# Macaron transformer block: gated feed-forward, stick-breaking attention, gated feed-forward

A Trainium2 kernel in Tile, and a series of changes to it. Each change is traced through the code, then its result is given.

The fp32 operands are split, mostly by `split`, into a high and a low F32R part, and `mm3` sums three TensorE products per pair in PSUM. The two feed-forward halves, apart from `first_pair`, use seven block products in place of eight (`seven`, `SEVEN`) and keep their intermediates in DRAM tiles. Between them the attention runs over eight head pairs: `qkv` steps, scores, scans and value products are placed at times in `plan`, sorted, and traced in that order. ScalarE and VectorE evacuate PSUM, Pool scales keys and weights, and SP issues the DMAs. The scheduler derives the waits for data from traced reads and writes, gives a tile its slot at its first write, and frees a slot after the tile's last access; `marks` and `as_at` only give later code an earlier priority.

## The inputs

The reference program's inputs, by name, type and shape:

~~~text
x: float32 [1, 1024, 1024]
l0_ff1_norm: float32 [1024]
l0_ff1_w_in: float32 [1024, 5632]
l0_ff1_w_out: float32 [2816, 1024]
l0_mix_norm: float32 [1024]
l0_sb_w_qkv: float32 [1024, 3072]
l0_sb_q_norm: float32 [64]
l0_sb_k_norm: float32 [64]
l0_sb_w_o: float32 [1024, 1024]
l0_ff2_norm: float32 [1024]
l0_ff2_w_in: float32 [1024, 5632]
l0_ff2_w_out: float32 [2816, 1024]
l1_ff1_norm: float32 [1024]
l1_ff1_w_in: float32 [1024, 5632]
l1_ff1_w_out: float32 [2816, 1024]
l1_mix_norm: float32 [1024]
l1_lru_w_in: float32 [1024, 2048]
l1_lru_conv_w: float32 [4, 1024]
l1_lru_conv_b: float32 [1024]
l1_lru_w_r: float32 [16, 64, 64]
l1_lru_b_r: float32 [1024]
l1_lru_w_i: float32 [16, 64, 64]
l1_lru_b_i: float32 [1024]
l1_lru_lambda: float32 [1024]
l1_lru_w_o: float32 [1024, 1024]
l1_ff2_norm: float32 [1024]
l1_ff2_w_in: float32 [1024, 5632]
l1_ff2_w_out: float32 [2816, 1024]
~~~

## The kernel

This version passes the check below.

~~~python
from contextlib import ExitStack, contextmanager
from functools import partial
import concourse.bass as bass
import concourse.tile as tile
from concourse import mybir
from concourse._compat import with_exitstack
from concourse.masks import make_identity
F32 = mybir.dt.float32
F32R = mybir.dt.float32r
I32 = mybir.dt.int32
AF = mybir.ActivationFunctionType
ALU = mybir.AluOpType
AX = mybir.AxisListType
PSUM = bass.MemoryType.PSUM
P = 128
T = 1024
D = 1024
F = 2816
H = 16
DH = 64
NT = T // P
KD = D // P
NJ = F // P
NP = H // 2
EPS = 1e-6
NHALF = 512
ORDER = (4, 5, 6, 7, 0, 1, 2, 3)
BANKS = {"bz": 3, "bq": 2, "bt": 2, "bo": 1, "ka": 2, "kc": 2, "kb": 4, "ma": 4, "mb": 4}
ON_POOL = {"wo0", "wo1", "wo2", "wo3"}
PARTS = {"a": 10.0, "b": 14.0, "c": 21.0, "d": 16.0}
PAIR = sum(PARTS.values())
UNITS = {"a": (1, 1), "b": (0, 0), "c": (1, 0), "d": (0, 1)}
BEFORE = {"a": (0, 1), "b": (1, 1), "c": (0, 0), "d": (1, 0)}
FILLS = {"a": 4, "b": 6, "c": 8, "d": 6}
LOADS = (("c", 14.0), ("c", 15.0), ("d", 9.0), ("d", 10.0))
SHARES = (("b", 6.0), ("b", 11.0), ("c", 3.0), ("c", 9.0), ("c", 15.0), ("d", 1.5), ("d", 5.0), ("d", 8.5))
TURN, APPLY = 4.0, 2.3
RAW = 6
RH = 4
H_TILES = 8
U_TILES = 18
PLACES = (9, 10, 11, 12, 8, 13, 14, 15, 4, 5, 6, 7, 3, 0, 2, 1)
IN_TURN = ("ka", "kc", "kb", "ma", "mb")
CHUNK = 256
NQ = NJ // 2
CHUNKS = ((0, 1), (2, 3), (4, 5), (6, 7), (8, 9), (10,))
SEVEN = (
    (5, "ma", True, (((0, 0), -1), ((0, 1), 1))),
    (1, "mb", True, (((0, 0), 1), ((1, 1), 1))),
    (4, "ma", True, (((1, 0), 1),)),
    (3, "mb", True, (((0, 1), 1), ((1, 1), 1))),
    (7, "ma", False, (((0, 0), 1),)),
    (2, "mb", True, (((1, 0), 1), ((1, 1), -1))),
    (6, "ma", True, (((1, 1), 1),)),
)
EARLY_CHUNKS = 3
BY_BLOCK = 3
SOON = 40
ON_POOL_H = {2: (1,), 6: (1, 3, 5)}
W_OF = {
    1: ((0, 0), (1, 1), "add"), 2: ((0, 0),), 3: ((0, 1), (1, 1), "subtract"), 4: ((1, 0), (0, 0), "subtract"),
    5: ((1, 1),), 6: ((0, 0), (0, 1), "add"), 7: ((1, 0), (1, 1), "add"),
}
H_OF = {
    1: ((0, 0), (1, 1), "add"), 2: ((0, 1), (1, 1), "add"), 3: ((0, 0),), 4: ((1, 1),), 5: ((0, 0), (1, 0), "add"),
    6: ((0, 1), (0, 0), "subtract"), 7: ((1, 0), (1, 1), "subtract"),
}
SHARE = 7
EARLY = ("bq",)
ROUND = ("bq", "bt", "bq", "bt", "bo")
@with_exitstack
def macaron_kernel(ctx, tc, x, g1, w1_in, w1_out, gm, w_qkv, gq, gk, w_o, g2, w2_in, w2_out, out):
    nc = tc.nc
    act, dve, pool_e, pe, sp = nc.scalar, nc.vector, nc.gpsimd, nc.tensor, nc.sync
    cpool = ctx.enter_context(tc.tile_pool(name="cpool", bufs=1))
    dram = ctx.enter_context(tc.tile_pool(name="dram", bufs=1, space=bass.MemoryType.DRAM))
    turn = [0]
    place = {"u": 0, "rp": 0, "raw": 0, "rh": 0, "h": 0}
    def lane(name):
        return pool_e if name in ON_POOL else dve
    @contextmanager
    def pools(*names, side=None):
        with ExitStack() as s:
            yield {n: s.enter_context(tc.tile_pool(name=n, bufs=2, side=side, reuse_waits="tile")) for n in names}
    psum = []
    @contextmanager
    def banks(name):
        with tc.tile_pool(name=name, bufs=1, space=PSUM, reuse_waits="tile") as p:
            psum.append((p, {}))
            yield
            psum.pop()
    @contextmanager
    def as_at(mark):
        now = tc.cur_priority
        tc.cur_priority = mark
        yield
        tc.cur_priority = now
    @contextmanager
    def sooner(n):
        n = min(n, tc.cur_priority)
        tc.cur_priority -= n
        yield
        tc.cur_priority += n
    def bank(tag):
        p, used = psum[-1]
        if tag not in IN_TURN:
            return p.tile([P, NHALF], F32, name=tag, bufs=BANKS[tag])
        i = used[tag] = (used.get(tag, -1) + 1) % BANKS[tag]
        return p.tile([P, NHALF], F32, name=f"{tag}{i}", bufs=1)
    def any_bank(tags=ROUND):
        turn[0] += 1
        return bank(tags[turn[0] % len(tags)])
    below = cpool.tile([P, 16], F32, name="below")
    ident = cpool.tile([P, P], F32, name="ident")
    make_identity(nc, ident)
    xh = cpool.tile([P, KD, T], F32R, name="xh")
    xl = cpool.tile([P, KD, T], F32R, name="xl")
    above = cpool.tile([P, 112], F32, name="above")
    pool_e.memset(below, 0.0)
    pool_e.memset(above, 0.0)
    x_keep = [dram.tile([T, D], F32, name=f"x_keep{i}") for i in range(2)]
    o_keep = [dram.tile([NP * P, T], F32, name=f"o_keep{n}") for n in "hl"]
    def split(raw, hi, lo, engine=None):
        act.activation(hi, raw, AF.Copy)
        (engine or dve).tensor_tensor(lo, raw, hi.bitcast(F32), op=ALU.subtract)
    def rsqrt(pool, ss, inv_n, y=None):
        shape = list(ss.shape)
        a, u = (pool.tile(shape, F32, name=f"rs_{n}", bufs=2 if y is None else 1) for n in "au")
        if y is None:
            y = pool.tile(shape, F32, name="rs_y")
            dve.tensor_scalar(a, ss, inv_n, EPS, op0=ALU.mult, op1=ALU.add)
        else:
            act.activation(a, ss, AF.Copy, scale=inv_n, bias=EPS)
        dve.tensor_scalar(y.bitcast(I32), a.bitcast(I32), -0.5, -550020641.0, op0=ALU.mult, op1=ALU.add)
        for _ in range(3):
            dve.scalar_tensor_tensor(out=u, in0=y, scalar=0.5, in1=a, op0=ALU.mult, op1=ALU.mult)
            dve.tensor_tensor(u, u, y, op=ALU.mult)
            dve.scalar_tensor_tensor(out=y, in0=u, scalar=1.5, in1=y, op0=ALU.subtract, op1=ALU.mult)
        return y
    def load_gain(pl, g):
        t = pl["xs"].tile([P, D], F32, name="gain", bufs=1)
        sp.dma_start(t, g.broadcast_to([P, D]))
        return t
    HALVES = [slice(c * NHALF, (c + 1) * NHALF) for c in range(2)]
    def rows(tb):
        return slice(tb * P, (tb + 1) * P)
    def squares(pl, row, tbs, ss, halves=(0, 1)):
        for i, tb in enumerate(tbs):
            for h in halves:
                junk = pl["hs"].tile([P, NHALF], F32, name="hs", bufs=1)
                act.activation(junk, row(tb, h), AF.Square, accum_out=ss[:, i, h : h + 1])
    def norm(pl, row, tbs, gain, ss=None):
        n = len(tbs)
        if ss is None:
            ss = pl["xs"].tile([P, n, 2], F32, name="ss")
            squares(pl, row, tbs, ss)
        st = pl["xs"].tile([P, n], F32, name="st")
        dve.tensor_tensor(st, ss[:, :, 0], ss[:, :, 1], op=ALU.add)
        r = rsqrt(pl["xs"], st, 1.0 / D)
        turns = []
        for i, tb in enumerate(tbs):
            xs = pl["xs"].tile([P, D], F32, name="xs")
            for h in range(2):
                dve.scalar_tensor_tensor(
                    out=xs[:, HALVES[h]], in0=row(tb, h), scalar=r[:, i : i + 1], in1=gain[:, HALVES[h]],
                    op0=ALU.mult, op1=ALU.mult,
                )
            turns.append(partial(turned, xs, tb))
        return turns
    def turned(xs, tb, bk, tl=None):
        for d in range(2):
            tp = bank(bk)
            for k in range(4):
                pe.transpose(tp[:, k * P : (k + 1) * P], xs[:, (4 * d + k) * P : (4 * d + k + 1) * P], ident)
            dst = (slice(None), slice(4 * d, 4 * d + 4), slice(tb * P, (tb + 1) * P))
            tp = tp.rearrange("p (k c) -> p k c", c=P)
            split(tp, xh[dst], xl[dst])
            if tl is None:
                continue
            q = (slice(None), slice(None), slice(tb % 4 * P, (tb % 4 + 1) * P))
            t1, t2, t3, t4 = (t[q] for t in tl)
            if tb >= 4:
                act.activation(t4 if d else t1, tp, AF.Copy)
            elif d == 0:
                act.activation(t3, tp, AF.Copy)
                dve.tensor_tensor(t1, tp, t1, op=ALU.subtract)
            else:
                dve.tensor_tensor(t3, tp, t3, op=ALU.subtract)
                dve.tensor_tensor(t2, tp, t1, op=ALU.subtract)
                pool_e.tensor_tensor(t4, t4, t2, op=ALU.subtract)
    def mm3(dst, pairs, start=True, stop=True, onto=False):
        n = len(pairs)
        for i, ((ah, al), (bh, bl)) in enumerate(pairs):
            pe.matmul(dst, ah, bh, start=start and i == 0, stop=False, skip_group_check=onto)
            pe.matmul(dst, ah, bl, start=False, stop=False, skip_group_check=onto)
            pe.matmul(dst, al, bh, start=False, stop=stop and i == n - 1, skip_group_check=onto)
    def mixed(pl):
        return [pl[f"tl{i}"].tile([P, 4, NHALF], F32, name=f"tl{i}", bufs=1) for i in range(4)]
    def in_turn(pl, name, n, shape, dt):
        i = place[name] % n
        place[name] += 1
        return pl[f"{name}{i}"].tile(shape, dt, name=name, bufs=1)
    def raw_tile(pl):
        return in_turn(pl, "raw", RAW, [P, D], F32)
    def stream(pl, w_in, q, part):
        c0 = part * F + q * 2 * P
        halves = []
        for d in range(2):
            raw = raw_tile(pl).rearrange("p (k c) -> p k c", k=4)
            sp.dma_start(
                raw, w_in[d * NHALF : (d + 1) * NHALF, c0 : c0 + 2 * P].rearrange("(k p) c -> p k c", p=P)
            )
            halves.append(raw)
        return halves
    def columns(raw, j):
        return raw[:, :, j * P : (j + 1) * P]
    def operand_raw(pl, w_out, keep, m, c):
        qs = CHUNKS[c]
        n = len(qs)
        w_q = w_out.rearrange("(q j p) c -> p q j c", j=2, p=P)
        parts = []
        for j, h in W_OF[m][:2]:
            parts.append(raw_tile(pl).rearrange("p (q c) -> p q c", q=2)[:, :n])
            sp.dma_start(parts[-1], w_q[:, qs[0] : qs[0] + n, j, HALVES[h]])
        h = in_turn(pl, "rh", RH, [P, D], F32) if "rh0" in pl else raw_tile(pl)
        parts.append(h.rearrange("p (q c) -> p q c", q=2)[:, :n])
        sp.dma_start(parts[-1], keep[m][c])
        return parts
    def u_tile(pl):
        return in_turn(pl, "u", U_TILES, [P, 4, P], F32R)
    def small(pl, name):
        if name == "h":
            return in_turn(pl, "h", H_TILES, [P, NHALF], F32)
        return pl[name].tile([P, NHALF], F32, name=name, bufs={"s": 5, "sf": 4, "g": 5}[name])
    def unit(pl, src, engine):
        hi, lo = u_tile(pl), u_tile(pl)
        split(src, hi, lo, engine)
        return hi, lo
    T0, T1 = HALVES[1], HALVES[0]
    def first_pair(pl, raws, turns):
        place["u"] = place["h"] = 0
        us = {
            (j, part): [unit(pl, columns(raws[part][d], j), pool_e) for d in range(2)]
            for j in range(2)
            for part in range(2)
        }
        turns = list(turns)
        hb = {}
        for t, c in ((0, T0), (1, T1)):
            ps = {key: bank("ka" if key[1] == 0 else "kc") for key in us}
            for c0 in range(0, NHALF, CHUNK):
                cc = slice(c.start + c0, c.start + c0 + CHUNK)
                for key, w in us.items():
                    if key == (1, 1) and turns:
                        turns.pop(0)()
                    mm3(
                        ps[key][:, c0 : c0 + CHUNK],
                        [
                            ((w[k // 4][0][:, k % 4], w[k // 4][1][:, k % 4]), (xh[:, k, cc], xl[:, k, cc]))
                            for k in range(KD)
                        ],
                    )
            for j in range(2):
                h = small(pl, "h")
                g = pl[f"h{place['h'] + 3}"].tile([P, NHALF], F32, name="h", bufs=1)
                act.activation(g, ps[j, 0], AF.Silu)
                dve.tensor_tensor(h, ps[j, 1], g, op=ALU.mult)
                hb[j, t] = h
        return hb
    def ffn_in(pl, w_in, keep, tl, hb, right, last):
        def put(q, hb):
            c = next(i for i, qs in enumerate(CHUNKS) if q in qs)
            for m in (3, 4, 1, 2, 6, 5, 7):
                of = H_OF[m]
                src = hb[of[0]]
                if len(of) == 3:
                    src = small(pl, "h")
                    dve.tensor_tensor(src, hb[of[0]], hb[of[1]], op=getattr(ALU, of[2]))
                sp.dma_start(keep[m][c][:, q - CHUNKS[c][0], :], src)
        parts = []
        for i in (0, 1, 3):
            hi, lo = (pl[f"t{i}{n}"].tile([P, 4, NHALF], F32R, name=f"t{i}{n}", bufs=1) for n in "hl")
            for k in (slice(0, 2), slice(2, 4)):
                split(tl[i][:, k], hi[:, k], lo[:, k])
            parts.append([(hi[:, k], lo[:, k]) for k in range(4)])
        split(tl[2], xh[:, 0:4, T1], xl[:, 0:4, T1])
        right.close()
        def quarter(d, c):
            return [(xh[:, 4 * d + k, c], xl[:, 4 * d + k, c]) for k in range(4)]
        b11, b21, b22 = quarter(0, T0), quarter(1, T0), quarter(1, T1)
        t1, t2, t4 = parts
        t3 = quarter(0, T1)
        def prepare(raw):
            a11, a12, a21, a22 = (columns(raw[d], j) for j in range(2) for d in range(2))
            f = {}
            us = {}
            def mix(n, x, y, op):
                f[n] = small(pl, "sf").rearrange("p (k c) -> p k c", c=P)
                dve.tensor_tensor(f[n], x, y, op=op)
            us["a11"] = unit(pl, a11, pool_e)
            mix("s1", a21, a22, ALU.add)
            us["s1"] = unit(pl, f["s1"], pool_e)
            mix("s2", f["s1"], a11, ALU.subtract)
            us["a12"] = unit(pl, a12, pool_e)
            us["s2"] = unit(pl, f["s2"], pool_e)
            mix("s4", a12, f["s2"], ALU.subtract)
            us["s4"] = unit(pl, f["s4"], pool_e)
            mix("s3", a11, a21, ALU.subtract)
            us["s3"] = unit(pl, f["s3"], pool_e)
            us["a22"] = unit(pl, a22, pool_e)
            return us
        def product(b, w, xs, fresh):
            mm3(b, [((w[0][:, k], w[1][:, k]), xs[k]) for k in range(4)], start=fresh, onto=not fresh)
        def seven(us, result):
            def copy(b):
                s = small(pl, "s")
                act.activation(s, b, AF.Copy)
                return s
            def out(j, t, b, s):
                dve.tensor_tensor(result(j, t), b, s, op=ALU.add)
            a, c = bank("ka"), bank("kc")
            product(a, us["a11"], b11, True)
            s1 = copy(a)
            product(c, us["s1"], t1, True)
            s5 = copy(c)
            b = bank("kb")
            product(b, us["a12"], b21, True)
            out(0, 0, b, s1)
            product(a, us["s2"], t2, False)
            s2 = copy(a)
            product(c, us["s4"], b22, False)
            out(0, 1, c, s2)
            product(a, us["s3"], t3, False)
            s3 = copy(a)
            out(1, 1, a, s5)
            b = bank("kb")
            product(b, us["a22"], t4, True)
            out(1, 0, b, s3)
        more = ExitStack()
        pl = pl | more.enter_context(pools("sf", "s", "g", side="right"))
        before = hb
        for q in range(1, NQ):
            gs, hb = {}, {}
            def gate(j, t):
                gs[j, t] = small(pl, "g")
                return gs[j, t]
            def up(j, t):
                hb[j, t] = small(pl, "h")
                return hb[j, t]
            with sooner(SOON if q == 1 else 0):
                us = prepare(stream(pl, w_in, q, 0))
            seven(us, gate)
            if q == 1:
                put(0, before)
            for g in gs.values():
                act.activation(g, g, AF.Silu)
            us = prepare(stream(pl, w_in, q, 1))
            if q == NQ - 1:
                last()
            seven(us, up)
            for k, h in hb.items():
                pool_e.tensor_tensor(h, h, gs[k], op=ALU.mult)
            put(q, hb)
        more.close()
    def ffn_out(pl, w_out, keep, x_from, ahead, at):
        place["rp"] = 0
        x_sb = [pl[f"x{h}"].tile([P, NT, NHALF], F32, name=f"x{h}", bufs=1) for h in range(2)]
        def room(n):
            i = PLACES[place["rp"] % len(PLACES)]
            place["rp"] += 1
            return pl[f"rp{i}"].tile([P, 2, NHALF], F32R, name="rp", bufs=1)[:, :n]
        def operands(m, c):
            n = len(CHUNKS[c])
            *w, h = ahead.pop((m, c), None) or operand_raw(pl, w_out, keep, m, c)
            if len(w) == 2:
                dve.tensor_tensor(w[0], w[0], w[1], op=getattr(ALU, W_OF[m][2]))
            wh, wl, hh, hl = (room(n) for _ in range(4))
            split(w[0], wh, wl, pool_e)
            split(h, hh, hl, pool_e if c in ON_POOL_H.get(m, ()) else dve)
            return (wh, wl), (hh, hl)
        def load(th, h):
            for tb in range(4 * (1 - th), 4 * (1 - th) + 4):
                sp.dma_start(x_sb[h][:, tb, :], x_from[rows(tb), HALVES[h]])
        open_banks = {}
        loaded = set()
        for m, tag, fresh, goes in SEVEN:
            last = m == SEVEN[-1][0]
            if fresh:
                open_banks[tag] = [bank(tag) for _ in range(4)]
            bs = open_banks[tag]
            ops = [operands(m, c) for c in range(len(CHUNKS))]
            for (th, h), _ in goes:
                if (th, h) not in loaded:
                    load(th, h)
                    loaded.add((th, h))
            def add(ts, cs):
                for c in cs:
                    (wh, wl), (hh, hl) = ops[c]
                    for i, q in enumerate(CHUNKS[c]):
                        for t in ts:
                            s = slice(t * P, (t + 1) * P)
                            mm3(
                                bs[t], [((hh[:, i, s], hl[:, i, s]), (wh[:, i], wl[:, i]))],
                                fresh and q == 0, q == NQ - 1, not fresh,
                            )
            n = len(CHUNKS) - BY_BLOCK if last else len(CHUNKS)
            for c in range(n):
                add(range(4), [c])
                at(x_sb, m, c)
            for t in range(4):
                add([t], range(n, len(CHUNKS)))
                for (th, h), sign in goes:
                    xc = x_sb[h][:, 4 * (1 - th) + t, :]
                    dve.scalar_tensor_tensor(
                        out=xc, in0=bs[t], scalar=0.5 * sign, in1=xc, op0=ALU.mult, op1=ALU.add
                    )
                if last:
                    at(x_sb, m, f"block {t}")
            at(x_sb, m, "end")
    def keeps(name):
        return {
            m: [dram.tile([P, len(qs), NHALF], F32, name=f"{name}_{m}_{c}") for c, qs in enumerate(CHUNKS)]
            for m in range(1, 8)
        }
    STREAM = (
        *(f"u{i}" for i in range(8, 16)), *(f"h{i}" for i in range(H_TILES)), *(f"u{i}" for i in range(8)),
        *(f"u{i}" for i in range(16, U_TILES)),
    )
    SECOND = (*(f"rh{i}" for i in range(RH)), *(f"rp{i}" for i in range(len(PLACES))), "x0", "x1")
    RAWS = [f"raw{i}" for i in range(RAW)]
    MIXED = [f"tl{i}" for i in (0, 1, 3, 2)]
    SPLIT = [f"t{i}{n}" for i in (0, 1, 3) for n in "hl"]
    def early(pl, w_out, keep, ahead):
        for c in range(EARLY_CHUNKS):
            m = SEVEN[0][0]
            ahead[m, c] = operand_raw(pl, w_out, keep, m, c)
    keep = keeps("k1")
    pending = []
    with pools(*RAWS) as pr:
        ops = {}
        right = ExitStack()
        tl = mixed(right.enter_context(pools(*MIXED, side="right")))
        with banks("ps1"), pools(*STREAM) as pa:
            with pools("x") as px, pools("xs", "hs", side="right") as pl:
                rows_of = {}
                def load_x(tbs):
                    for tb in tbs:
                        rows_of[tb] = px["x"].tile([P, D], F32, name="x", bufs=NT)
                        sp.dma_start(rows_of[tb], x[rows(tb), :])
                def normed(tbs):
                    pending.extend(norm(pl, lambda tb, h: rows_of[tb][:, HALVES[h]], tbs, gain))
                def turn_rows(tbs):
                    while pending:
                        pending.pop(0)("kb", tl)
                    if tbs:
                        normed(tbs)
                load_x(ORDER[:2])
                gain = load_gain(pl, g1)
                ahead = [stream(pr, w1_in, 0, 0)]
                load_x(ORDER[2:4])
                ahead.append(stream(pr, w1_in, 0, 1))
                load_x(ORDER[4:])
                normed(ORDER[:2])
                turn_rows(ORDER[2:4])
                hb = first_pair(
                    pa | pr, ahead, [lambda i=i: turn_rows(ORDER[i : i + 2]) for i in (4, 6, 8)]
                )
            with pools(*SPLIT) as pt:
                ffn_in(pa | pr | pt, w1_in, keep, tl, hb, right, lambda: early(pr, w1_out, keep, ops))
        norms = ExitStack()
        pn = norms.enter_context(pools("xs", "hs", side="right"))
        with banks("ps2"), pools(*SECOND) as pl:
            gain_m = load_gain(pn, gm)
            half = pn["xs"].tile([P, 4, 2], F32, name="half", bufs=1)
            def at(x_sb, m, where):
                def row(tb, h):
                    return x_sb[h][:, tb, :]
                def store(tbs, hs):
                    for tb in tbs:
                        for h in hs:
                            sp.dma_start(x_keep[0][rows(tb), HALVES[h]], row(tb, h))
                def turn_rows(bk, n):
                    for _ in range(n):
                        pending.pop(0)(bk)
                if (m, where) == (7, "end"):
                    pending.extend(norm(pn, row, (4, 5), gain_m))
                    store((4, 5, 6, 7), (0, 1))
                elif (m, where) == (2, 3):
                    turn_rows("ma", 2)
                elif (m, where) == (2, "end"):
                    squares(pn, row, range(4), half, (0,))
                    pending.extend(norm(pn, row, (6, 7), gain_m))
                    store(range(4), (0,))
                elif m == 6 and str(where).startswith("block"):
                    t = int(where[-1])
                    turn_rows("mb", (2, 0, 1, 1)[t])
                    squares(pn, row, (t,), half[:, t : t + 1], (1,))
                    pending.extend(norm(pn, row, (t,), gain_m, half[:, t : t + 1]))
                    store((t,), (1,))
            ffn_out(pl | pr, w1_out, keep, x, ops, at)
    on_banks = ExitStack()
    on_banks.enter_context(banks("psa"))
    marks = []
    with ExitStack() as stack:
        pl = dict(stack.enter_context(pools(
            "raw_qkv", "wq1", "wq0", "wq2", "wq3", "vst0", "qk1", "qk0", "vst1", "st1", "st0", "sq",
        )))
        g_sb = []
        for nm, src in (("gq", gq), ("gk", gk)):
            t = cpool.tile([P, 1], F32, name=nm + "_sb")
            sp.dma_start(t, src)
            g_sb.append(t)
        def weights_of(p, state, behind=None):
            wh, wl = state["wq"] = {}, {}
            def step(n, k):
                if k % 4 == 0:
                    wq = pl[f"wq{(2 * p + k // 4) % 4}"]
                    state["h"], state["l"] = (wq.tile([P, 4, 3 * P], F32R, name=f"wq{n}", bufs=1) for n in "hl")
                h_, l_ = state["h"], state["l"]
                raw = pl["raw_qkv"].tile([P, 2, 3, P], F32, name="raw_qkv")
                src = w_qkv[k * P : (k + 2) * P, :].rearrange("(k p) (a c) -> p k a c", p=P, a=3)
                for i in range(2):
                    sp.dma_start(raw[:, i], src[:, i, :, p * P : (p + 1) * P])
                ks = slice(k % 4, k % 4 + 2)
                raw = raw.rearrange("p k a c -> p k (a c)")
                if behind:
                    there = behind[n]()
                    pool_e.tensor_tensor(h_[:, k % 4, 0:1], there, there, op=ALU.mult)
                act.activation(h_[:, ks], raw, AF.Copy)
                for i in range(2):
                    k_ = k % 4 + i
                    pool_e.tensor_tensor(l_[:, k_, :], raw[:, i, :], h_[:, k_, :].bitcast(F32), op=ALU.subtract)
                    wh[k + i], wl[k + i] = h_[:, k % 4 + i, :], l_[:, k % 4 + i, :]
            return [partial(step, i // 2, k) for i, k in enumerate((4, 6, 0, 2) if p == 0 else (0, 2, 4, 6))]
        def qkv(p, state):
            def start(half):
                if half:
                    state["v"] = pl[f"vst{p % 2}"].tile([P, NT, 4, DH], F32R, name="vst", bufs=1)
                state["qk", half] = pl[f"qk{half}"].tile([P, 4, 6, DH], F32, name=f"qk{half}", bufs=1)
                state["ssq"] = pl["sq"].tile([P, 4, 4], F32, name="ssq", bufs=1)
            def step(half, i, ks):
                if i == 0 and ks.start == 0:
                    start(half)
                if ks.start == 0:
                    state["ps"] = bank("bq")
                room, ps = state["ps"][:, 3 * P :], state["ps"][:, : 3 * P]
                wh, wl = state["wq"]
                t = rows(half * 4 + i)
                mm3(ps, [((xh[:, k, t], xl[:, k, t]), (wh[k], wl[k])) for k in ks], ks.start == 0, ks.stop == KD)
                if ks.stop == KD:
                    finish(half, i, ps, room)
            def finish(half, i, ps, room):
                qk, ssq, vst = state["qk", half], state["ssq"], state["v"]
                sq = pl["sq"].tile([P, 4, DH], F32, name="sq")
                act.activation(sq.rearrange("p a b -> p (a b)"), ps[:, : 2 * P], AF.Square)
                act.activation(qk[:, i, 0:4].rearrange("p a b -> p (a b)"), ps[:, : 2 * P], AF.Copy)
                pv = ps[:, 2 * P :].rearrange("p (a b) -> p a b", b=DH)
                vh = vst[:, half * 4 + i, 0:4:3, :]
                act.activation(vh, pv, AF.Copy)
                dve.tensor_tensor(vst[:, half * 4 + i, 1:3, :], pv, vh.bitcast(F32), op=ALU.subtract)
                dve.tensor_reduce(out=ssq[:, i, :], in_=sq, axis=AX.X, op=ALU.add)
                if i < 3:
                    return
                y = rsqrt(pl["sq"], ssq.rearrange("p a b -> p (a b)"), 1.0 / DH, room[:, :16])
                y = y.rearrange("p (a b) -> p a b", b=4)
                r = pl["sq"].tile([P, 4, 4], F32, name="r", bufs=1)
                dve.tensor_scalar(r[:, :, 0:2], y[:, :, 2:4], 1.0, None, op0=ALU.mult)
                rk = r[:, :, 0:1].unsqueeze(3).to_broadcast([P, 4, 2, DH])
                kv = qk[:, :, 2:3, :].to_broadcast([P, 4, 2, DH])
                pool_e.tensor_tensor(qk[:, :, 4:6, :], kv, rk, op=ALU.mult)
                for to in (2, 3):
                    rk = r[:, :, 1:2].to_broadcast([P, 4, DH])
                    pool_e.tensor_tensor(qk[:, :, to, :], qk[:, :, 3, :], rk, op=ALU.mult)
                f = state["f", half] = pl["sq"].tile([P, 2, 4, 2], F32, name=f"f{half}")
                for n, c in enumerate((0.125, -0.125)):
                    dve.tensor_scalar(f[:, n], y[:, :, 0:2], c, None, op0=ALU.mult)
            return [
                partial(step, half, i, ks)
                for half in (1, 0)
                for i in range(4)
                for ks in (range(0, 3), range(3, 6), range(6, KD))
            ]
        def turned_qk(qk, a0):
            tp = bank("bz")
            for i in range(4):
                src = qk[:, i, a0 : a0 + 2, :].rearrange("p a b -> p (a b)")
                pe.transpose(tp[:, i * P : (i + 1) * P], src, ident)
            return tp
        def parts(tp, g, hi, lo):
            act.activation(hi, tp, AF.Copy, scale=g)
            dve.scalar_tensor_tensor(out=lo, in0=tp, scalar=g, in1=hi.bitcast(F32), op0=ALU.mult, op1=ALU.subtract)
        def prep_q(state, half):
            tp = turned_qk(state["qk", half], 0)
            for i in range(2):
                own, other = slice(i * DH, (i + 1) * DH), slice((1 - i) * DH, (2 - i) * DH)
                q_s = state["q", i, half] = pl[f"st{half}"].tile([P, NHALF], F32R, name=f"q_s{half}")
                parts(tp[own], g_sb[0][own], q_s[own], q_s[other])
        def prep_k(state, hd, half):
            kh_s, kl_s = state["k", hd, half] = [
                pl[f"st{half}"].tile([P, NHALF], F32R, name=f"k{n}_s{half}") for n in "hl"
            ]
            parts(turned_qk(state["qk", half], 4 - 2 * hd), g_sb[1], kh_s, kl_s)
        def scores(state, hd, half):
            w = state["w", hd, half] = {}
            def step(tb, kb):
                L = T - tb * P
                if kb == half:
                    t = pl["w"].tile([P, T - tb % 4 * P], F32, name=f"w{hd}{tb % 4}", bufs=1)
                    om = t[:, L : 2 * L] if half else pl["om"].tile([P, T], F32, name="om")
                    state["om"], w[tb] = om, t[:, :L]
                om, wt = state["om"], w[tb]
                q = state["q", hd, half][:, (tb % 4) * P : (tb % 4 + 1) * P]
                s0 = max(tb * P, kb * NHALF)
                n = (kb + 1) * NHALF - s0
                c0 = s0 - tb * P
                off = P if n == P else 0
                z = bank("bz")
                keys = slice(s0 - off - kb * NHALF, NHALF)
                for i in range(2):
                    pe.matmul(z[:, : off + n], q, state["k", hd, kb][i][:, keys], start=i == 0, stop=i == 1)
                z = z[:, off : off + n]
                for to, sign in ((wt[:, c0 : c0 + n], 0), (z, 1)):
                    act.activation(to, z, AF.Sigmoid, scale=state["f", half][:, sign, tb % 4, hd : hd + 1])
                least = first[:, P : P + 1].to_broadcast([P, n]) if c0 else first[:, :n]
                dve.tensor_tensor_scan(
                    om[:, c0 : c0 + n], z, least, initial=om[:, c0 - 1 : c0] if c0 else 0.0,
                    op0=ALU.mult, op1=ALU.max,
                )
                if c0 == 0:
                    pool_e.memset(wt[:, 0:1], 0.0)
                c1 = max(c0, 1)
                pool_e.tensor_tensor(wt[:, c1 : c0 + n], wt[:, c1 : c0 + n], om[:, c1 - 1 : c0 + n - 1], op=ALU.mult)
            return [partial(step, tb, kb) for tb in range(half * 4, half * 4 + 4) for kb in range(half, 2)]
        def values(state, p, hd, half):
            own, other = slice(hd * DH, (hd + 1) * DH), slice((1 - hd) * DH, (2 - hd) * DH)
            tb0 = half * 4
            now = {}
            def blocks(sb):
                return min(4, sb - tb0 + 1)
            def turn(sbs):
                w = state["w", hd, half]
                tp = bank("bt")
                n = 0
                for sb in sbs:
                    for i in range(max(blocks(sb), 2)):
                        c = (sb - tb0 - i) * P
                        src = w[tb0 + i][:, c : c + P] if i < blocks(sb) else first[:, P : 2 * P]
                        pe.transpose(tp[:, n : n + P], src, ident)
                        n += P
                th, tl = now[sbs] = [pl["th"].tile([P, NHALF], F32R, name=n) for n in ("th", "tl")]
                split(tp[:, :n], th[:, :n], tl[:, :n])
            def apply(sbs):
                if hd == 0 and sbs[0] == NT - 1:
                    state["o", half] = pl["o"].tile([P, NHALF], F32, name=f"o{half}", bufs=1)
                if sbs[0] == NT - 1:
                    now["o"] = bank("bo")
                ot = now["o"]
                c = 0
                ts = now.pop(sbs)
                for sb in sbs:
                    n = max(blocks(sb), 2) * P
                    vv = state["v"][:, sb, 2 * hd : 2 * hd + 2, :].rearrange("p a b -> p (a b)")
                    for i, t in enumerate(ts):
                        start, stop = sb == NT - 1 and i == 0, sb == tb0 and i == 1
                        pe.matmul(ot[:, :n], vv, t[:, c : c + n], start=start, stop=stop)
                    c += n
                if sbs[-1] > tb0:
                    return
                o = state["o", half]
                act.activation(o[own, :], ot[other, :], AF.Copy)
                dve.tensor_tensor(o[own, :], ot[own, :], o[own, :], op=ALU.add)
                if hd == 1 and p < NP - 1:
                    oh, ol = (
                        pl["w"].tile([P, T - i * P], F32R, name=f"w1{i}", bufs=1)[:, :NHALF] for i in (2, 3)
                    )
                    split(o, oh, ol)
                    for to, src in zip(o_keep, (oh, ol)):
                        sp.dma_start(to[rows(p), HALVES[half]], src.bitcast(F32))
                elif hd == 1:
                    split(o, xh[:, p, HALVES[half]], xl[:, p, HALVES[half]])
            groups = [(sb,) for sb in range(NT - 1, tb0 + 1, -1)] + [(tb0 + 1, tb0)]
            return [(partial(turn, sbs), partial(apply, sbs)) for sbs in groups]
        def load_o(half):
            for i in range(NP - 1):
                for to, src in zip((xh, xl), o_keep):
                    sp.dma_start(to[:, i, HALVES[half]].bitcast(F32), src[rows(i), HALVES[half]])
        states = [{} for _ in range(NP)]
        plan = []
        def spread(steps, t0, t1, at=0.5):
            plan.extend((t0 + (t1 - t0) * (i + at) / len(steps), f) for i, f in enumerate(steps))
        steps = qkv(0, states[0])
        for f in weights_of(0, states[0]):
            f()
        for i, f in enumerate(steps[:12]):
            f()
        while pending:
            pending.pop(0)("bt")
        norms.close()
        pl.update(stack.enter_context(pools("om", "w", "first", "th", "o")))
        first = pl["first"].tile([P, NHALF], F32, name="first", bufs=1)
        pool_e.memset(first, 0.0)
        dve.tensor_copy(first[:, :P], ident)
        spread(steps[12:], -26.0, -6.0)
        spread(weights_of(1, states[1]), -20.0, -2.0)
        for p in range(-1, NP):
            this = states[p] if p >= 0 else None
            nxt = states[p + 1] if p < NP - 1 else None
            start, t = {}, PAIR * p
            for part, span in PARTS.items():
                start[part], t = t, t + span
            def put(part, t, f):
                plan.append((start[part] + t, f))
            for part, span in PARTS.items():
                state = nxt if part == "d" else this
                if state is not None:
                    spread(scores(state, *UNITS[part]), start[part], start[part] + span, 0.5)
                if this is not None:
                    groups = values(this, p, *BEFORE[part])
                    for i, (to_turn, to_apply) in enumerate(groups):
                        t = TURN + (span - TURN) * i / len(groups)
                        put(part, t, to_turn)
                        put(part, t + APPLY, to_apply)
            if nxt is not None:
                if p >= 0:
                    fills = qkv(p + 1, nxt)
                    for part, span in PARTS.items():
                        for i in range(FILLS[part]):
                            put(part, (span - (3.0 if part == "d" else 0.0)) * (i + 0.5) / FILLS[part], fills.pop(0))
                put("c", 15.0, partial(prep_q, nxt, 1))
                put("c", 17.5, partial(prep_k, nxt, 0, 1))
                put("d", 8.0, partial(prep_k, nxt, 1, 1))
            if this is not None:
                put("a", 5.0, partial(prep_q, this, 0))
                put("a", 7.5, partial(prep_k, this, 0, 0))
                put("b", 8.0, partial(prep_k, this, 1, 0))
            if 0 <= p < NP - 2:
                held = (lambda s=nxt: s["qk", 1][:, 0, 4, 0:1], lambda s=nxt: s["qk", 0][:, 2, 0, 0:1])
                for at, f in zip(LOADS, weights_of(p + 2, states[p + 2], held)):
                    put(*at, f)
            if p == NP - 2:
                put("c", 10.0, partial(load_o, 1))
                put("d", 15.5, lambda: marks.append(tc.cur_priority))
            if p == NP - 1:
                put("a", 2.5, partial(load_o, 0))
                for at in SHARES:
                    put(*at, lambda: marks.append(tc.cur_priority))
        for _, f in sorted(plan, key=lambda e: e[0]):
            f()
    right = ExitStack()
    tl = mixed(right.enter_context(pools(*MIXED, side="right")))
    keep = keeps("k2")
    after = ExitStack()
    pr = after.enter_context(pools(*RAWS))
    pn = norms.enter_context(pools("xs", "hs", side="right"))
    with pools("pb", "x0", "pa", "pc", "x1") as pl:
        pl = pl | pr | pn
        x_sb = [pl[f"x{h}"].tile([P, NT, NHALF], F32, name=f"x{h}", bufs=1) for h in range(2)]
        def out_weights(c, k, name):
            raw = raw_tile(pl)
            sp.dma_start(
                raw.rearrange("p (k c) -> p k c", k=2),
                w_o[k * P : (k + 2) * P, c].rearrange("(k p) c -> p k c", p=P),
            )
            h_, l_ = (pl[name].tile([P, D], F32R, name=name, bufs=4) for _ in range(2))
            split(raw, h_, l_, lane(f"wo{k // 2}") if c is HALVES[0] else dve)
            return [(h_[:, s], l_[:, s]) for s in HALVES]
        def project(tb, ks, h, tags):
            o = any_bank(tags)
            t = rows(tb)
            mm3(o, [((xh[:, k, t], xl[:, k, t]), wo[k]) for k in ks])
            dve.tensor_tensor(x_sb[h][:, tb, :], o, x_sb[h][:, tb, :], op=ALU.add)
        wo = []
        for k in range(0, NP, 2):
            with as_at(marks[0]):
                wo += out_weights(HALVES[0], k, "pb" if k < 4 else "pa")
        with as_at(marks[0]):
            for tb in ORDER:
                sp.dma_start(x_sb[0][:, tb, :], x_keep[0][rows(tb), HALVES[0]])
        for i, tb in enumerate(ORDER):
            with as_at(marks[1 + i]):
                project(tb, range(SHARE), 0, EARLY)
        for tb in ORDER:
            sp.dma_start(x_sb[1][:, tb, :], x_keep[0][rows(tb), HALVES[1]])
        gain = load_gain(pl, g2)
        for tb in ORDER:
            project(tb, range(SHARE, NP), 0, ROUND)
        wo = []
        for k in range(0, NP, 2):
            wo += out_weights(HALVES[1], k, "pb" if k < 4 else "pc")
        ahead = [stream(pr, w2_in, 0, part) for part in range(2)]
        for i, tb in enumerate(ORDER):
            project(tb, range(NP), 1, ("bt",))
            while pending:
                pending.pop(0)("bq", tl)
            for h, c in enumerate(HALVES):
                sp.dma_start(x_keep[1][rows(tb), c], x_sb[h][:, tb, :])
            if i % 2:
                pending.extend(norm(pl, lambda tb, h: x_sb[h][:, tb, :], ORDER[i - 1 : i + 1], gain))
    on_banks.close()
    def turn_rest():
        while pending:
            pending.pop(0)("kb", tl)
        norms.close()
    ops = {}
    with banks("ps3"), pools(*STREAM) as pa:
        hb = first_pair(pa | pr, ahead, [turn_rest])
        with pools(*SPLIT) as pt:
            ffn_in(pa | pr | pt, w2_in, keep, tl, hb, right, lambda: early(pr, w2_out, keep, ops))
    with banks("ps4"), pools(*SECOND) as pl:
        def at(x_sb, m, where):
            tbs, hs = (), ()
            if (m, where) == (7, "end"):
                tbs, hs = (4, 5, 6, 7), (0, 1)
            elif (m, where) == (2, "end"):
                tbs, hs = range(4), (0,)
            elif m == 6 and str(where).startswith("block"):
                tbs, hs = (int(where[-1]),), (1,)
            for tb in tbs:
                for h in hs:
                    sp.dma_start(out[rows(tb), HALVES[h]], x_sb[h][:, tb, :])
        ffn_out(pl | pr, w2_out, keep, x_keep[1], ops, at)
    after.close()
def kernel(**inputs):
    import numpy as np
    import concourse.bacc as bacc
    from concourse.bass_utils import run_bass_kernel_spmd
    def row(g):
        return np.asarray(g).reshape(1, D)
    def twice(g):
        return np.ascontiguousarray(np.concatenate([g, g]).reshape(P, 1))
    arrays = {
        "x": np.ascontiguousarray(np.asarray(inputs["x"])[0, ::-1]),
        "g1": row(inputs["l0_ff1_norm"]),
        "w1_in": inputs["l0_ff1_w_in"],
        "w1_out": inputs["l0_ff1_w_out"],
        "gm": row(inputs["l0_mix_norm"]),
        "w_qkv": inputs["l0_sb_w_qkv"],
        "gq": twice(inputs["l0_sb_q_norm"]),
        "gk": twice(inputs["l0_sb_k_norm"]),
        "w_o": inputs["l0_sb_w_o"],
        "g2": row(inputs["l0_ff2_norm"]),
        "w2_in": inputs["l0_ff2_w_in"],
        "w2_out": inputs["l0_ff2_w_out"],
    }
    arrays = {k: np.ascontiguousarray(v) for k, v in arrays.items()}
    nc = bacc.Bacc("TRN2", target_bir_lowering=False, num_devices=1, dynamic_dma_scratch_size=2048)
    aps = {
        k: nc.dram_tensor(k, v.shape, mybir.dt.from_np(v.dtype), kind="ExternalInput").ap()
        for k, v in arrays.items()
    }
    aps["out"] = nc.dram_tensor("out", (T, D), F32, kind="ExternalOutput").ap()
    with tile.TileContext(nc) as tc:
        macaron_kernel(tc, **aps)
    r = run_bass_kernel_spmd(nc, [arrays], core_ids=[0])
    return np.ascontiguousarray(r.results[0]["out"][::-1])[None]
~~~

## The check

Each version is built for the chip and then run in the instruction-level simulator with its race detector on. The run must end, and the outputs must be finite and agree with the reference within bounds. A version can fail by a data race (a PSUM bank conflict among them), a semaphore race, a deadlock, NaN or inf, wrong values, a read of memory that it has not written, or a refusal by the build. The simulator fills memory that was never written with NaN and refuses most reads of bytes that still belong to an earlier tile. Tile gives a tile its slot at its first write; tiles of one tag take their slots in the order in which the code first writes them, while other ready work may be reordered; a deadlock over slots is found when the kernel is built.

## Change 1, to the kernel above

~~~diff
--- before.py
+++ after.py
@@ -26,8 +26,8 @@
 NHALF = 512
 ORDER = (4, 5, 6, 7, 0, 1, 2, 3)
 BANKS = {"bz": 3, "bq": 2, "bt": 2, "bo": 1, "ka": 2, "kc": 2, "kb": 4, "ma": 4, "mb": 4}
-ON_POOL = {"wo0", "wo1", "wo2", "wo3"}
-PARTS = {"a": 10.0, "b": 14.0, "c": 21.0, "d": 16.0}
+ON_POOL = {"wo0", "wo1", "wo2", "wo3", "xl0", "xl2", "xl3", "xl4"}
+PARTS = {"a": 9.0, "b": 14.0, "c": 21.0, "d": 17.0}
 PAIR = sum(PARTS.values())
 UNITS = {"a": (1, 1), "b": (0, 0), "c": (1, 0), "d": (0, 1)}
 BEFORE = {"a": (0, 1), "b": (1, 1), "c": (0, 0), "d": (1, 0)}
~~~

The change adds four `xl` names to `ON_POOL` and moves one unit of plan time from part "a" to part "d". Two things are to be checked: whether every name passed to `lane` keeps its engine, and whether the shifted plan still lets the waits of the `pa` tiles be met.

`lane(f"wo{k // 2}")` in `out_weights` is the only call of `lane`, and k runs over 0, 2, 4, 6, so it receives "wo0" to "wo3". All four stand in the old set and in the new one, and no line passes an "xl" name. Every split keeps its engine.

`PAIR` stays 61. The six fills of "d" now fall at (17 − 3)·(i + 0.5)/6, from 1.17 to 12.83. The last runs `finish` for block 3 of half 0, the final Pool writes to `qk0`, and `marks[0]` is taken at "d" 15.5 of p = 6. The `held` reads stay behind their writes: `qk1` columns 4:6 are written at "c" 3.94 and read at 14.0 and 15.0; `qk0` block 2 is written at "d" 5.83 and read at 9.0 and 10.0.

The `pa` tiles reuse attention bytes and wait for `qk0`'s readers, the last being `prep_k` at "b" 8.0 of p = 7. It transposes into "bz" and needs no `pa` tile, so the wait is met.

Verdict: it passes the check.

Result: the version passed the check.

## Change 2, to the kernel above

~~~diff
--- before.py
+++ after.py
@@ -115,7 +115,7 @@
     make_identity(nc, ident)
     xh = cpool.tile([P, KD, T], F32R, name="xh")
     xl = cpool.tile([P, KD, T], F32R, name="xl")
-    above = cpool.tile([P, 112], F32, name="above")
+    above = cpool.tile([P, 104], F32, name="above")
     pool_e.memset(below, 0.0)
     pool_e.memset(above, 0.0)
     x_keep = [dram.tile([T, D], F32, name=f"x_keep{i}") for i in range(2)]
@@ -500,6 +500,7 @@
             ffn_out(pl | pr, w1_out, keep, x, ops, at)
     on_banks = ExitStack()
     on_banks.enter_context(banks("psa"))
+    last_k = cpool.tile([P, 1], F32, name="last_k")
     marks = []
     with ExitStack() as stack:
         pl = dict(stack.enter_context(pools(
@@ -732,7 +733,7 @@
             if this is not None:
                 put("a", 5.0, partial(prep_q, this, 0))
                 put("a", 7.5, partial(prep_k, this, 0, 0))
-                put("b", 8.0, partial(prep_k, this, 1, 0))
+                put("b", 8.0 if p < NP - 1 else 1.0, partial(prep_k, this, 1, 0))
             if 0 <= p < NP - 2:
                 held = (lambda s=nxt: s["qk", 1][:, 0, 4, 0:1], lambda s=nxt: s["qk", 0][:, 2, 0, 0:1])
                 for at, f in zip(LOADS, weights_of(p + 2, states[p + 2], held)):
@@ -744,6 +745,10 @@
                 put("a", 2.5, partial(load_o, 0))
                 for at in SHARES:
                     put(*at, lambda: marks.append(tc.cur_priority))
+        def note():
+            k = states[-1]["qk", 0][:, 3, 2, 0:1]
+            pool_e.tensor_tensor(last_k, k, k, op=ALU.mult)
+        put("a", 0.0, note)
         for _, f in sorted(plan, key=lambda e: e[0]):
             f()
     right = ExitStack()
@@ -752,16 +757,17 @@
     after = ExitStack()
     pr = after.enter_context(pools(*RAWS))
     pn = norms.enter_context(pools("xs", "hs", side="right"))
-    with pools("pb", "x0", "pa", "pc", "x1") as pl:
+    with pools("pb", "x0", "pa0", "pa1", "pa2", "pa3", "pc", "x1") as pl:
         pl = pl | pr | pn
         x_sb = [pl[f"x{h}"].tile([P, NT, NHALF], F32, name=f"x{h}", bufs=1) for h in range(2)]
-        def out_weights(c, k, name):
+        def room(name, n, bufs=4):
+            return [pl[name].tile([P, D], F32R, name=name, bufs=bufs) for _ in range(n)]
+        def out_weights(c, k, h_, l_):
             raw = raw_tile(pl)
             sp.dma_start(
                 raw.rearrange("p (k c) -> p k c", k=2),
                 w_o[k * P : (k + 2) * P, c].rearrange("(k p) c -> p k c", p=P),
             )
-            h_, l_ = (pl[name].tile([P, D], F32R, name=name, bufs=4) for _ in range(2))
             split(raw, h_, l_, lane(f"wo{k // 2}") if c is HALVES[0] else dve)
             return [(h_[:, s], l_[:, s]) for s in HALVES]
         def project(tb, ks, h, tags):
@@ -770,9 +776,12 @@
             mm3(o, [((xh[:, k, t], xl[:, k, t]), wo[k]) for k in ks])
             dve.tensor_tensor(x_sb[h][:, tb, :], o, x_sb[h][:, tb, :], op=ALU.add)
         wo = []
-        for k in range(0, NP, 2):
-            with as_at(marks[0]):
-                wo += out_weights(HALVES[0], k, "pb" if k < 4 else "pa")
+        with as_at(marks[0]):
+            h0, l0, h2, l2 = room("pb", 4)
+            l4, h4, h6, l6 = (room(f"pa{i}", 1, 1)[0] for i in range(4))
+            pool_e.tensor_tensor(l4[:, 0:1], last_k, last_k, op=ALU.mult)
+            for k, hi, lo in ((0, h0, l0), (2, h2, l2), (4, h4, l4), (6, h6, l6)):
+                wo += out_weights(HALVES[0], k, hi, lo)
         with as_at(marks[0]):
             for tb in ORDER:
                 sp.dma_start(x_sb[0][:, tb, :], x_keep[0][rows(tb), HALVES[0]])
@@ -786,12 +795,12 @@
             project(tb, range(SHARE, NP), 0, ROUND)
         wo = []
         for k in range(0, NP, 2):
-            wo += out_weights(HALVES[1], k, "pb" if k < 4 else "pc")
+            wo += out_weights(HALVES[1], k, *room("pb" if k < 4 else "pc", 2))
         ahead = [stream(pr, w2_in, 0, part) for part in range(2)]
         for i, tb in enumerate(ORDER):
             project(tb, range(NP), 1, ("bt",))
-            while pending:
-                pending.pop(0)("bq", tl)
+            for bk in ("bz", "bz" if i == 6 else "bq")[: len(pending)]:
+                pending.pop(0)(bk, tl)
             for h, c in enumerate(HALVES):
                 sp.dma_start(x_keep[1][rows(tb), c], x_sb[h][:, tb, :])
             if i % 2:
~~~

The change splits `pa` into four pools, gates `l4` behind a `last_k` written by `note`, moves the last pair's second `prep_k` earlier, and uses "bz" for late transposes. Two things are to be checked: whether `note` reads a `qk0` column already written, and whether first writes to `pa0`–`pa3` at `marks[0]` wait on no release that needs work queued behind them.

`note` reads `states[-1]["qk", 0][:, 3, 2, 0:1]`. Block 3 of half 0 is finished by the 24th `qkv` step, at "d" (16 − 3)·5.5/6 = 11.92 of p = 6: ScalarE copies columns 0:4, then Pool overwrites column 2 with the scaled keys of column 3. `put` holds the last trip's `start`, so `note` stands at "a" 0.0 of p = 7, 4.08 units later. The column is written, and so is `last_k` before the Pool write to `l4` reads it.

From the end of `cpool` the raws take 24,576 bytes, `pb` and `x0` 16,384 each, so `pa0` starts at 57,344 and `pa3` at 69,632. Beneath them lie `vst0` (55,296), `qk1` (63,488) and `qk0` (69,632). Pair 6's `vst0` is last read by `apply` at "d" 16.59, `qk1` by `prep_k` at "d" 8.0, `qk0` by `prep_k` at "b" 1.0 of p = 7.

Those steps use "bz" and "bo" banks and no `pa` tile. The gate reads `last_k` in `cpool`, not `qk0`, so every release comes from work that needs nothing behind it.

Verdict: it passes the check.

Result: the version passed the check.

## Change 3, on top of change 2

~~~diff
--- before.py
+++ after.py
@@ -115,7 +115,7 @@
     make_identity(nc, ident)
     xh = cpool.tile([P, KD, T], F32R, name="xh")
     xl = cpool.tile([P, KD, T], F32R, name="xl")
-    above = cpool.tile([P, 104], F32, name="above")
+    above = cpool.tile([P, 112], F32, name="above")
     pool_e.memset(below, 0.0)
     pool_e.memset(above, 0.0)
     x_keep = [dram.tile([T, D], F32, name=f"x_keep{i}") for i in range(2)]
@@ -757,11 +757,11 @@
     after = ExitStack()
     pr = after.enter_context(pools(*RAWS))
     pn = norms.enter_context(pools("xs", "hs", side="right"))
-    with pools("pb", "x0", "pa0", "pa1", "pa2", "pa3", "pc", "x1") as pl:
+    with pools("pb", "x0", "pa", "pc", "x1") as pl:
         pl = pl | pr | pn
         x_sb = [pl[f"x{h}"].tile([P, NT, NHALF], F32, name=f"x{h}", bufs=1) for h in range(2)]
-        def room(name, n, bufs=4):
-            return [pl[name].tile([P, D], F32R, name=name, bufs=bufs) for _ in range(n)]
+        def room(name, n):
+            return [pl[name].tile([P, D], F32R, name=name, bufs=4) for _ in range(n)]
         def out_weights(c, k, h_, l_):
             raw = raw_tile(pl)
             sp.dma_start(
@@ -778,8 +778,9 @@
         wo = []
         with as_at(marks[0]):
             h0, l0, h2, l2 = room("pb", 4)
-            l4, h4, h6, l6 = (room(f"pa{i}", 1, 1)[0] for i in range(4))
+            (l4,) = room("pa", 1)
             pool_e.tensor_tensor(l4[:, 0:1], last_k, last_k, op=ALU.mult)
+            l6, h4, h6 = room("pa", 3)
             for k, hi, lo in ((0, h0, l0), (2, h2, l2), (4, h4, l4), (6, h6, l6)):
                 wo += out_weights(HALVES[0], k, hi, lo)
         with as_at(marks[0]):
~~~

The change merges `pa0`–`pa3` back into one four-slot pool `pa`, writing `l4` before the other three tiles are requested, and restores `above` to 112 columns. Two things are to be checked: whether the first-write order gives `l4`, `h4`, `h6` and `l6` slots whose waits can all be met, and whether `cpool` with `last_k` and the wider `above` leaves room for every pool.

The gate `pool_e.tensor_tensor(l4[:, 0:1], last_k, last_k, op=ALU.mult)` is the first write into `pa`; the splits then write `h4`, `h6` and `l6`. That is four tiles for `bufs=4`, so none waits for another's slot. Their bytes lie over `vst0`, `qk1` and `qk0`, whose last readers are `apply` at "d" 16.59 and `prep_k` at "d" 8.0 of p = 6, and `prep_k` at "b" 1.0 of p = 7. None of these reads a `pa` or `pb` tile. The gate's input is the `cpool` tile that `note` writes at "a" 0.0, so the gate is no reader of `qk0`. All waits can be met.

`cpool` holds 64 + 512 + 65,536 + 448 bytes per partition, plus 32 each for `gq_sb`, `gk_sb` and `last_k`: 66,656. The attention pools are the widest set: 111,104 up to `sq` and 49,152 for `om`, `w`, `first`, `th` and `o`. The sum is 226,912. The Trainium skill's SBUF page gives 229,376 bytes per partition; less `dynamic_dma_scratch_size=2048`, 227,328 remain. Everything fits.

Verdict: it passes the check.

Result: the version passed the check.

## Change 4, on top of change 2

~~~diff
--- before.py
+++ after.py
@@ -26,13 +26,13 @@
 NHALF = 512
 ORDER = (4, 5, 6, 7, 0, 1, 2, 3)
 BANKS = {"bz": 3, "bq": 2, "bt": 2, "bo": 1, "ka": 2, "kc": 2, "kb": 4, "ma": 4, "mb": 4}
-ON_POOL = {"wo0", "wo1", "wo2", "wo3"}
-PARTS = {"a": 10.0, "b": 14.0, "c": 21.0, "d": 16.0}
+ON_POOL = {"wo0", "wo1", "wo2", "wo3", "xl0", "xl2", "xl3", "xl4"}
+PARTS = {"a": 9.0, "b": 14.0, "c": 21.0, "d": 17.0}
 PAIR = sum(PARTS.values())
 UNITS = {"a": (1, 1), "b": (0, 0), "c": (1, 0), "d": (0, 1)}
 BEFORE = {"a": (0, 1), "b": (1, 1), "c": (0, 0), "d": (1, 0)}
-FILLS = {"a": 4, "b": 6, "c": 8, "d": 6}
-LOADS = (("c", 14.0), ("c", 15.0), ("d", 9.0), ("d", 10.0))
+FILLS = {"a": 3, "b": 6, "c": 8, "d": 7}
+LOADS = (("a", 6.0), ("b", 8.0), ("d", 2.0), ("d", 8.0))
 SHARES = (("b", 6.0), ("b", 11.0), ("c", 3.0), ("c", 9.0), ("c", 15.0), ("d", 1.5), ("d", 5.0), ("d", 8.5))
 TURN, APPLY = 4.0, 2.3
 RAW = 6
~~~

The change adds names to `ON_POOL`, shifts a unit of plan time from "a" to "d", moves one fill likewise, and spreads `LOADS` over parts "a", "b" and "d". Two things are to be checked: whether each `held` column of `qk1` and `qk0` is written before its `weights_of` step reads it, and whether `FILLS` still places all of `qkv`'s steps before `prep_q` and `prep_k` need them.

`held[0]` is `s["qk", 1][:, 0, 4, 0:1]`, read by Pool in the first two `weights_of` steps, now at "a" 6.0 and "b" 8.0. Columns 4:6 are written only past `if i < 3:`, in the twelfth `qkv` step. `FILLS` puts three steps in "a" and six in "b", so that step is third in "c", at 21·2.5/8 = 6.56. At "a" 6.0 only the steps of 1.5 and 4.5 are traced; `start` has requested the new `qk1`, but its first copy comes at 7.5.

No earlier write orders this read. The pool has one `qk1` slot, and at p = 0 column 4 of it still holds pair 0's keys. Pool reads pair 1's `qk1` in bytes that belong to pair 0's, which the simulator refuses. On a chip the value would be harmless: `act.activation(h_[:, ks], raw, AF.Copy)` overwrites the product.

`held[1]` at "d" 2.0 also precedes its write, at "d" 7.0, but stands 40 units later. The second place holds: half 1 ends before "c" 15.0, and half 0 at "d" 13.0.

Verdict: it reads memory that it has not written, or goes out of bounds.

Result: the version read memory that it had not written, or went out of bounds.

~~~text
RuntimeError: Attempt to read data for sbuf tensor qk1_6691 (id: 1106) accessed memory that's potentially conflicting with
  - qk1_6246 (line 540, id: 1065)
~~~

## Change 5, to the kernel above

~~~diff
--- before.py
+++ after.py
@@ -565,12 +565,12 @@
                 y = y.rearrange("p (a b) -> p a b", b=4)
                 r = pl["sq"].tile([P, 4, 4], F32, name="r", bufs=1)
                 dve.tensor_scalar(r[:, :, 0:2], y[:, :, 2:4], 1.0, None, op0=ALU.mult)
-                rk = r[:, :, 0:1].unsqueeze(3).to_broadcast([P, 4, 2, DH])
-                kv = qk[:, :, 2:3, :].to_broadcast([P, 4, 2, DH])
+                rk = r[:, :, 1:2].unsqueeze(3).to_broadcast([P, 4, 2, DH])
+                kv = qk[:, :, 3:4, :].to_broadcast([P, 4, 2, DH])
                 pool_e.tensor_tensor(qk[:, :, 4:6, :], kv, rk, op=ALU.mult)
-                for to in (2, 3):
-                    rk = r[:, :, 1:2].to_broadcast([P, 4, DH])
-                    pool_e.tensor_tensor(qk[:, :, to, :], qk[:, :, 3, :], rk, op=ALU.mult)
+                for to in (3, 2):
+                    rk = r[:, :, 0:1].to_broadcast([P, 4, DH])
+                    pool_e.tensor_tensor(qk[:, :, to, :], qk[:, :, 2, :], rk, op=ALU.mult)
                 f = state["f", half] = pl["sq"].tile([P, 2, 4, 2], F32, name=f"f{half}")
                 for n, c in enumerate((0.125, -0.125)):
                     dve.tensor_scalar(f[:, n], y[:, :, 0:2], c, None, op0=ALU.mult)
~~~

The change swaps the key heads in `finish`, so that columns 4 and 5 of `qk` take head 1's scaled keys and columns 2 and 3 take head 0's. Two things are to be checked: whether each in-place multiply reads its source column before that column is overwritten, and whether `prep_k`, through `4 - 2 * hd`, picks the columns holding the keys of head `hd`.

The first Pool multiply reads column 3 and writes columns 4:6, before any line changes column 3. The loop `for to in (3, 2):` then writes column 3 from column 2, and last column 2 from itself. Every source is still unscaled when it is read, so each column is scaled once. After it, columns 4 and 5 hold column 3 times `r[:, :, 1:2]`, and columns 2 and 3 hold column 2 times `r[:, :, 0:1]`.

Columns 0:4 come from `ps[:, : 2 * P]` as q of head 0, q of head 1, k of head 0, k of head 1. `prep_k` calls `turned_qk(state["qk", half], 4 - 2 * hd)`: for head 0 it takes columns 4 and 5, now head 1's keys; for head 1 it takes columns 2 and 3, now head 0's.

`prep_q` is unchanged, and `scores` pairs `state["q", hd, half]` with `state["k", hd, kb]`. So each head's queries meet the other head's keys, in both halves of all eight pairs, while `values` still applies head `hd`'s own v. The attention weights, and the output, are wrong.

Verdict: it gives wrong values.

Result: the version gave wrong values.

~~~text
output 0 (1, 1024, 1024): relative error 4.983e-01 (under 2e-2 is asked for); farthest at (0, 488, 289): -0.5169773101806641 for -66.60025024414062
~~~

## Change 6, on top of change 3

~~~diff
--- before.py
+++ after.py
@@ -745,10 +745,6 @@
                 put("a", 2.5, partial(load_o, 0))
                 for at in SHARES:
                     put(*at, lambda: marks.append(tc.cur_priority))
-        def note():
-            k = states[-1]["qk", 0][:, 3, 2, 0:1]
-            pool_e.tensor_tensor(last_k, k, k, op=ALU.mult)
-        put("a", 0.0, note)
         for _, f in sorted(plan, key=lambda e: e[0]):
             f()
     right = ExitStack()
@@ -760,14 +756,16 @@
     with pools("pb", "x0", "pa", "pc", "x1") as pl:
         pl = pl | pr | pn
         x_sb = [pl[f"x{h}"].tile([P, NT, NHALF], F32, name=f"x{h}", bufs=1) for h in range(2)]
-        def room(name, n):
+        def room(name, n=4):
             return [pl[name].tile([P, D], F32R, name=name, bufs=4) for _ in range(n)]
-        def out_weights(c, k, h_, l_):
+        def out_weights(c, k, h_, l_, behind=None):
             raw = raw_tile(pl)
             sp.dma_start(
                 raw.rearrange("p (k c) -> p k c", k=2),
                 w_o[k * P : (k + 2) * P, c].rearrange("(k p) c -> p k c", p=P),
             )
+            if behind is not None:
+                pool_e.tensor_tensor(l_[:, 0:1], behind, behind, op=ALU.mult)
             split(raw, h_, l_, lane(f"wo{k // 2}") if c is HALVES[0] else dve)
             return [(h_[:, s], l_[:, s]) for s in HALVES]
         def project(tb, ks, h, tags):
@@ -777,12 +775,11 @@
             dve.tensor_tensor(x_sb[h][:, tb, :], o, x_sb[h][:, tb, :], op=ALU.add)
         wo = []
         with as_at(marks[0]):
-            h0, l0, h2, l2 = room("pb", 4)
-            (l4,) = room("pa", 1)
-            pool_e.tensor_tensor(l4[:, 0:1], last_k, last_k, op=ALU.mult)
-            l6, h4, h6 = room("pa", 3)
+            h0, l0, h2, l2 = room("pb")
+            h4, l6, l4, h6 = room("pa")
+            last_k = states[-1]["qk", 0][:, 3, 2, 0:1]
             for k, hi, lo in ((0, h0, l0), (2, h2, l2), (4, h4, l4), (6, h6, l6)):
-                wo += out_weights(HALVES[0], k, hi, lo)
+                wo += out_weights(HALVES[0], k, hi, lo, last_k if k == 4 else None)
         with as_at(marks[0]):
             for tb in ORDER:
                 sp.dma_start(x_sb[0][:, tb, :], x_keep[0][rows(tb), HALVES[0]])
~~~

The change removes `note`, points `last_k` at the last pair's `qk0` column, and moves the gating Pool write of `l4` into `out_weights`, after its `raw` load. Two things are to be checked: whether `qk0` may be read after its pool has closed, with its bytes still its own, and whether the `pa` tiles' first-write order yields slots without a circular wait.

`last_k = states[-1]["qk", 0][:, 3, 2, 0:1]` stands after the attention stack has closed, and the Pool write for k = 4 reads it. The column was written at "d" 11.92 of p = 6, so the data exists. A tile is released after its last accessor, so this read also keeps `qk0` alive past its pool. The `cpool` tile of that name is now neither read nor written.

Counted from the end of `cpool`, `pa` spans 57,344 to 73,728 and `qk0` 69,632 to 75,776: they share 4,096 bytes. `room("pa")` lists `h4` first, but slots go by first write, and that is the Pool write of `l_[:, 0:1]`, so `l4` leads. It needs its place in `pa`; that place waits for `qk0`'s release; the release waits for this very instruction. The circle is closed.

`h4`, `h6` and `l6` follow `l4`, so the raws of k = 4 and 6 hold `raw1` and `raw2`. Projections lacking `wo[4]` to `wo[6]` hold both "bq" banks and all four `pb` slots, so the second half's splits into `pb` find no slots; `pc`, from 73,728, lies on `qk0` too, so the splits into it wait as well, and the `w2_in` streams find no raw slots.

Verdict: it deadlocks.

Result: the version deadlocked.

~~~text
DeadlockException: Deadlock detected!
Tile raw_13428 (needed by I-13429, InstDMACopy from kernel.py::210) is waiting for a slot of tag 'raw' (without tag= or offset=, a tile's tag is its name) of pool 'raw1' (bufs=1); all of that tag's slots are held by raw_13153.
Tile raw_13430 (needed by I-13431, InstDMACopy from kernel.py::210) is waiting for a slot of tag 'raw' (without tag= or offset=, a tile's tag is its name) of pool 'raw2' (bufs=1); all of that tag's slots are held by raw_13158.
Tile raw_13432 (needed by I-13433, InstDMACopy from kernel.py::210) is waiting for a slot of tag 'raw' (without tag= or offset=, a tile's tag is its name) of pool 'raw3' (bufs=1); all of that tag's slots are held by raw_13406.
[cut]
~~~
